# A change to a kernel

A Trainium2 kernel in raw Bass. Each change is traced through the code before it is run; then its result is given, and at the end why.

## The inputs

From the reference program:

~~~python
D_MODEL = 2048
BATCH = 1
SEQ = 256
DEPTH = 1
DEC_BATCH = 8
DEC_SEQ = 8
PAST_LEN = 256
PAGE_SIZE = 128
HEAD_DIM = 128
NSA_HEADS = 8
NSA_KV_HEADS = 2
NSA_GROUP = NSA_HEADS // NSA_KV_HEADS
CMP_LEN = 32
CMP_STRIDE = 16
SEL_BLOCK = 64
SEL_TOP_N = 16
WINDOW = 512
FORCE_BONUS = 1.0e4
MOBA_HEADS = 4
MOBA_BLOCK = 256
MOBA_TOP_K = 3
MEM_HEADS = 4
N_MEM = 256
NSA_Q_BLOCK = 64
MOBA_Q_BLOCK = 32
NSA_WIDTH = NSA_HEADS * HEAD_DIM
NSA_KV_WIDTH = NSA_KV_HEADS * HEAD_DIM
MOBA_WIDTH = MOBA_HEADS * HEAD_DIM
MEM_WIDTH = MEM_HEADS * HEAD_DIM
N_BRANCH = 3
IN_SPLITS = (NSA_WIDTH, 2 * NSA_KV_WIDTH, 2 * NSA_KV_WIDTH, 2 * NSA_KV_WIDTH, 3 * NSA_HEADS, NSA_WIDTH,
             MOBA_WIDTH, 2 * MOBA_WIDTH, MOBA_WIDTH, MEM_WIDTH, MEM_WIDTH, N_BRANCH * D_MODEL)
IN_WIDTH = sum(IN_SPLITS)
RMS_EPS = 1e-6
NEG_INF = -1e30
kernel_name = 'hybrid_nsa_moba_memory_step'
_drawn_inputs = setup_inputs
def setup_inputs(seed: int = 0) -> dict:
    key = jax.random.key(seed)
    ks = jax.random.split(key, 24)
    f32 = jnp.float32
    n_pages = PAST_LEN // PAGE_SIZE
    n_pool = (5 * DEC_BATCH * n_pages + 3) // 4
    win_rows = min(WINDOW, PAST_LEN)
    def nrm(k, shape, scale):
        return jax.random.normal(k, shape, f32) * scale
    page_table = jax.random.permutation(ks[0], n_pool)[:DEC_BATCH * n_pages].reshape(DEC_BATCH, n_pages).astype(jnp.int32)
    return {
        'x_prompt': nrm(ks[1], (BATCH, SEQ, D_MODEL), 1.0),
        'x_sample': nrm(ks[2], (DEC_BATCH, DEC_SEQ, D_MODEL), 1.0),
        'cache_cmp_kv': nrm(ks[3], (DEPTH, n_pool, PAGE_SIZE, 2, NSA_KV_HEADS, HEAD_DIM), 1.0),
        'cache_sel_kv': nrm(ks[4], (DEPTH, n_pool, PAGE_SIZE, 2, NSA_KV_HEADS, HEAD_DIM), 1.0),
        'cache_moba_kv': nrm(ks[5], (DEPTH, n_pool, PAGE_SIZE, 2, MOBA_HEADS, HEAD_DIM), 1.0),
        'cache_win_kv': nrm(ks[6], (DEPTH, DEC_BATCH, win_rows, 2, NSA_KV_HEADS, HEAD_DIM), 1.0),
        'cache_mem_kv': nrm(ks[7], (DEPTH, DEC_BATCH, N_MEM, 2, MEM_HEADS, HEAD_DIM), 1.0),
        'page_table': page_table,
        'mem_prompt': nrm(ks[8], (BATCH, N_MEM, D_MODEL), 1.0),
        'norm_g': 1.0 + nrm(ks[9], (DEPTH, D_MODEL), 0.1),
        'w_in': nrm(ks[10], (DEPTH, D_MODEL, IN_WIDTH), D_MODEL ** -0.5),
        'phi_pos': nrm(ks[11], (DEPTH, 2, CMP_LEN, HEAD_DIM), 0.1),
        'phi_w1': nrm(ks[12], (DEPTH, 2, CMP_LEN, HEAD_DIM, HEAD_DIM), (CMP_LEN * HEAD_DIM) ** -0.5),
        'phi_w2': nrm(ks[13], (DEPTH, 2, HEAD_DIM, HEAD_DIM), HEAD_DIM ** -0.5),
        'mem_norm_g': 1.0 + nrm(ks[14], (DEPTH, D_MODEL), 0.1),
        'w_mem_kv': nrm(ks[15], (DEPTH, D_MODEL, 2 * MEM_WIDTH), D_MODEL ** -0.5),
        'w_br_nsa': nrm(ks[16], (DEPTH, NSA_WIDTH, D_MODEL), NSA_WIDTH ** -0.5),
        'w_br_moba': nrm(ks[17], (DEPTH, MOBA_WIDTH, D_MODEL), MOBA_WIDTH ** -0.5),
        'w_br_mem': nrm(ks[18], (DEPTH, MEM_WIDTH, D_MODEL), MEM_WIDTH ** -0.5),
        'w_out': nrm(ks[19], (DEPTH, D_MODEL, D_MODEL), D_MODEL ** -0.5),
        'final_norm_g': 1.0 + nrm(ks[20], (D_MODEL,), 0.1),
    }
def setup_inputs(seed=0):
    import zlib
    import numpy as np
    out = dict(_drawn_inputs(seed))
    spreads = {}
    factors = {'phi_pos': 5.805}
    for name, (base, spread) in spreads.items():
        noise = np.random.default_rng([zlib.crc32(name.encode()), seed]).standard_normal(out[name].shape)
        drawn = base * np.exp(spread * noise) if base else spread * noise
        out[name] = jnp.asarray(drawn.astype(out[name].dtype))
    for name, factor in factors.items():
        out[name] = (out[name] * factor).astype(out[name].dtype)
    return out
~~~

## The kernel

This version passes the check below. Parts that the changes do not touch are left out, as marked.

~~~python
import numpy as np
import concourse.bass as bass
from concourse import mybir
from contextlib import ExitStack
P = 128
D_MODEL, SEQ, DEC_BATCH, DEC_SEQ, PAST, PAGE = 2048, 256, 8, 8, 256, 128
HD, NSA_H, GROUPS, MOBA_H, MEM_H, N_MEM = 128, 8, 2, 4, 4, 256
REP = NSA_H // GROUPS
CMP_LEN, CMP_STRIDE = 32, 16
N_CMP = SEQ // CMP_STRIDE - 1
EPS = 1e-6
NEG = -1e30
KB = D_MODEL // P
N_SMP = DEC_BATCH * DEC_SEQ
TOK = SEQ + N_SMP
HEADS = NSA_H + MOBA_H + MEM_H
PAGES = PAST // PAGE
KEYS_S = PAST + DEC_SEQ
SEQS = DEC_BATCH + 1
# ... lines 20 to 22 left out
NG = 3 * NSA_H
J_K, J_MEM, J_CMP, J_Q, J_PHI, J_V, J_Z, J_G0, J_MRG, J_OUT, J_END = 0, 4, 8, 10, 16, 20, 24, 32, 40, 64, 72
NGP = 32
f32 = mybir.dt.float32
# ... lines 27 to 31 left out
class Chain:
# ... lines 33 to 40 left out
    def add(self, ins):
# ... lines 42 to 46 left out
    def link(self, ins):
        self.wait(self.add(ins))
    def settle(self):
        self.n, self.at = self.n + self.at, 0
def build(nc, A):
    ctx = ExitStack()
    with ctx:
# ... lines 54 to 59 left out
        def at(name, shape, dt, offset):
            size = 4 * int(np.prod(shape[1:]))
            assert offset % 32 == 0 and offset + size <= LIMIT - 64, (name, offset, size)
            return nc.alloc_sbuf_tensor_at(name, shape, dt, offset=offset)
        def fixed(name, shape, dt=f32):
            t = at(name, shape, dt, top[0])
            top[0] += -(-4 * int(np.prod(shape[1:])) // 32) * 32
            return t
# ... lines 68 to 72 left out
        ident = fixed("ident", [P, P])
# ... lines 74 to 76 left out
        dist = fixed("dist", [P, 2 * SEQ])
        mask_cmp = fixed("mask_cmp", [P, 2, CMP_STRIDE])
        vis_cmp = fixed("vis_cmp", [P, 2, NSA_H])
        slopes = fixed("slopes", [P, 16])
        gate_rows = fixed("gate_rows", [P, 3, NG])
        gate_smp = fixed("gate_smp", [P, DEC_BATCH])
        gate_smpc = fixed("gate_smpc", [64, DEC_BATCH])
        pages = fixed("pages", [1, DEC_BATCH * PAGES], i32)
# ... lines 85 to 92 left out
        q_smp = fixed("q_smp", [P, DEC_BATCH, HEADS, DEC_SEQ])
        k_smp = fixed("k_smp", [P, 8, N_SMP])
        F = top[0]
        Z_, O_, Q_, K_, V_, G_ = F, F + 20480, F + 40960, F + 61440, F + 81920, F + 94208
# ... lines 97 to 104 left out
        cmp_t = at("cmp_t", [P, 2, 2 * SEQS + 1, SEQ], f32, Z_)
        q_t = at("q_t", [P, HEADS, TOK], f32, Q_)
# ... lines 107 to 116 left out
        z_t = at("z_t", [P, HEADS, TOK], f32, Z_)
        o_t = at("o_t", [P, HEADS, TOK], f32, O_)
        g0_t = at("g0_t", [P, KB, TOK], f32, Q_)
        oz_hi = at("oz_hi", [P, HEADS, TOK], f32r, Z_)
        oz_lo = at("oz_lo", [P, HEADS, TOK], f32r, O_)
# ... lines 122 to 126 left out
        p_x = fixed("p_x", [P, 2, SEQ])
        assert top[0] <= K_ + 4 * 4 * TOK
        top[0] = G_ + 4608
        pt_ab = fixed("pt_ab", [P, 2, 512])
        pt_x = fixed("pt_x", [P, 2, SEQ])
        vc_g = fixed("vc_g", [P, P])
        z_tmp = fixed("z_tmp", [P, TOK])
        p_c = at("p_c", [P, 2, P], f32, Z_ + 15 * 4 * TOK)
        top[0] = K_
        pb_nsa = fixed("pb_nsa", [P, 3 * P])
        pb_moba = fixed("pb_moba", [P, 3 * P])
        pb_mem = fixed("pb_mem", [P, N_MEM])
        o_rows = fixed("o_rows", [P, 3, P])
        kt_nsa = fixed("kt_nsa", [P, 4, KEYS_S])
        kt_moba = fixed("kt_moba", [P, 4, KEYS_S])
        kt_mem = fixed("kt_mem", [P, 4, N_MEM])
        assert top[0] <= V_
        top[0] = V_
        vs_sel = fixed("vs_sel", [P, 2, 2 * P])
        vs_win = fixed("vs_win", [P, 2, 2 * P])
        vs_moba = fixed("vs_moba", [P, 2, 4 * P])
        vs_mem = fixed("vs_mem", [P, 2, 4 * P])
        assert top[0] <= G_
        top[0] = G_
# ... lines 151 to 158 stand in the diff
        vs_new = fixed("vs_new", [P, 8 * P])
        ptb = [fixed(f"ptb{n}", [P, 3, P]) for n in range(2)]
        top[0] = used_up
        oz = fixed("oz", [P, 2, TOK])
        g12 = fixed("g12", [P, 2, 2, TOK])
        assert top[0] <= F
        top[0] = K_ + 40960
        bt = fixed("bt", [P, 3, TOK])
        top[0] = Z_
        y_t = fixed("y_t", [P, KB, TOK])
        y_out = fixed("y_out", [P, KB, TOK])
        y_sq = fixed("y_sq", [P, 2, TOK])
        y_ss = fixed("y_ss", [P, TOK])
        y_last = fixed("y_last", [P, TOK])
        y_diag = fixed("y_diag", [P, 3, P])
        bank = [ctx.enter_context(nc.psum_tensor(f"bank{n}", [P, 512], f32)) for n in range(8)]
        W, (S0, S1, S2, P0, P1, OB) = bank[:2], bank[2:]
        gate_dram = nc.dram_tensor("gate_scratch", [N_SMP, NG], f32, kind="Internal").ap()
        vnew_dram = nc.dram_tensor("vnew_scratch", [N_SMP, 8 * P], f32, kind="Internal").ap()
        def two(name):
            return [sem(f"{name}{u}") for u in range(2)]
        raw_ready, hi_ready, lo_ready, mm_done, w_free = [two(n) for n in ("raw_ready", "hi_ready", "lo_ready", "mm_done", "w_free")]
# ... lines 181 to 193 left out
        (b_staged, kt_in, vs_in, bs_ready, bvc_rdy, bmax_rdy, bexp_done, bp_ready, bpt_ready, bpt_copied, brow_ready,
         brow_copied, bo_ready, bo_copied, pad_zero, new_zero, pc_zero, pb_zero, bias_in) = [
            sem(n) for n in ("b_staged kt_in vs_in bs_ready bvc_rdy bmax_rdy bexp_done bp_ready bpt_ready bpt_copied "
                             "brow_ready brow_copied bo_ready bo_copied pad_zero new_zero pc_zero pb_zero bias_in").split()]
# ... lines 198 to 211 left out
        def _(sp):
# ... lines 213 to 247 left out
            for b in range(DEC_BATCH):
# ... lines 249 to 251 left out
            weight_tiles(J_CMP + 1 + DEC_BATCH, J_V)
# ... lines 253 to 269 left out
            def load_values(b):
# ... lines 271 to 276 left out
                sp.dma_start(vs_new[0:DEC_SEQ, :], vnew_dram[b * DEC_SEQ:(b + 1) * DEC_SEQ, :]).then_inc(vs_in, 16)
            for i in range(NSA_H):
                weight_tile(1, J_Z + i + 1)
                if i == NSA_H - 1:
                    sp.wait_ge(o_ready, NSA_H)
# ... lines 282 to 285 left out
                if i == NSA_H - 2:
                    sp.wait_ge(s_ready, 3 * NSA_H)
# ... lines 288 to 290 left out
                if i == NSA_H - 1:
                    sp.wait_ge(bs_ready, 3)
                    load_keys(1)
            for b in range(DEC_BATCH):
                weight_tile(1, J_G0 + b + 1)
                if b + 1 < DEC_BATCH:
# ... lines 297 to 299 left out
                if b + 2 < DEC_BATCH:
# ... lines 301 to 310 left out
        def _(pool):
# ... lines 312 to 317 left out
            for dst, name in ((w_phi2, "phi_w2"), (dist, "dist"), (mask_cmp, "mask_cmp"),
                              (vis_cmp, "vis_cmp"), (slopes, "slopes"), (ident, "ident")):
                pool.dma_start(dst[:], A[name]).then_inc(consts_in, 16)
            pool.wait_ge(g_rows, 2)
            pool.dma_start(gate_dram, gate_rows[64:P, 2, :]).then_inc(gate_wr, 16)
            pool.wait_ge(gate_wr, 16)
            src = gate_dram.rearrange("(b t) (h k) -> k h t b", t=DEC_SEQ, k=3)
            for k in range(3):
                for h in range(NSA_H):
                    if k == 0:
                        dst = gate_smpc[h * DEC_SEQ:(h + 1) * DEC_SEQ, :]
                    else:
                        r0 = (k - 1) * 64 + h * DEC_SEQ
                        dst = gate_smp[r0:r0 + DEC_SEQ, :]
                    with nc.allow_non_contiguous_dma(reason="few gates"):
                        pool.dma_start(dst, src[k, h]).then_inc(gate_rd, 16)
            for u in range(2):
                pool.wait_ge(mm_done[u], J_MEM + 5)
            pool.dma_start(cmp_t[:, :, 2 * SEQS, :], A["phi_pos"]).then_inc(pos_in, 16)
            for u in range(2):
                pool.wait_ge(w_free[u], J_CMP + 2 + 1)
            pool.dma_start(A["mem_out"][0:4].rearrange("t p c -> p t c"), kv_t[:, 12:16, 0:N_MEM]).then_inc(kv_out, 16)
            pool.dma_start(A["kv_out"][0:12].rearrange("t p c -> p t c"), kv_t[:, 0:12, :]).then_inc(kv_out, 16)
            for u in range(2):
                pool.wait_ge(w_free[u], J_V + 1)
            nc.gpsimd.tensor_copy(q_smp[:].rearrange("p b h t -> p h b t"), q_t[:, :, SEQ:TOK].rearrange("p h (b t) -> p h b t", t=DEC_SEQ)).then_inc(smp_saved, 1)
            nc.gpsimd.tensor_copy(k_smp[:], kv_t[:, 4:12, SEQ:TOK]).then_inc(smp_saved, 1)
# ... lines 345 to 351 stand in the diff
            pool.wait_ge(s_ready, 3 * NSA_H)
            for b in range(DEC_BATCH):
                if b:
                    pool.wait_ge(bs_ready, 3 * b)
                cols = slice(b * DEC_SEQ, (b + 1) * DEC_SEQ)
                nc.gpsimd.tensor_copy(kt_nsa[:, :, PAST:KEYS_S], k_smp[:, 0:4, cols]).then_inc(b_staged, 1)
                nc.gpsimd.tensor_copy(kt_moba[:, :, PAST:KEYS_S], k_smp[:, 4:8, cols]).then_inc(b_staged, 1)
                nc.gpsimd.tensor_copy(qb_pad[:, :, 0:DEC_SEQ], q_smp[:, b, NSA_H:HEADS, :]).then_inc(b_staged, 1)
                if b == 0:
                    pool.wait_ge(o_ready, NSA_H)
                    nc.gpsimd.memset(vs_new[:], 0.0).then_inc(new_zero, 1)
            for n in range(DEC_BATCH):
                pool.wait_ge(mm_done[1], J_MRG + 2 * n + 2)
                pool.dma_start(A["win_old"][n], A["cache_win"][n]).then_inc(win_wr, 16)
            for u in range(2):
                pool.wait_ge(mm_done[u], J_OUT + 1)
            pool.dma_start(y_t[:], A["x_t"]).then_inc(y_in, 16)
            pool.wait_ge(mrg_rdy, KB)
            nc.gpsimd.memset(y_ss[:], 0.0).then_inc(y_sums, 1)
            with pool.Fori(0, KB // 2 - 1) as k:
                for u in range(2):
                    pool.wait_ge(w_free[u], k + (J_OUT + 2))
                    nc.gpsimd.tensor_tensor(y_sq[:, u, :], one(y_t, k * 2 + u), one(y_t, k * 2 + u), ALU.mult).then_inc(y_sums, 1)
                    pool.wait_ge(y_sums, k * 4 + (2 * u + 2))
                    nc.gpsimd.tensor_tensor(y_ss[:], y_ss[:], y_sq[:, u, :], ALU.add).then_inc(y_sums, 1)
# ... lines 377 to 379 left out
            nc.gpsimd.tensor_tensor(y_ss[:], y_ss[:], y_sq[:, 0, :], ALU.add).then_inc(y_sums, 1)
            pool.wait_ge(win_wr, 16 * DEC_BATCH)
# ... lines 382 to 385 left out
        def _(act):
            def split_hi(u, j):
                act.wait_ge(raw_ready[u], j * 16 + 16)
                act.wait_ge(mm_done[u], j + 1)
                nc.scalar.activation(w_hi[:, u], raw[:, u], ACT.Copy).then_inc(hi_ready[u], 1)
# ... lines 391 to 407 left out
            for n in range(4):
                act.wait_ge(raw1_in[n], 16)
                nc.scalar.activation(w_hi[:, 1, 4 * n:4 * n + 4], raw[:, 1, 4 * n:4 * n + 4], ACT.Copy).then_inc(hi1_rdy, 1)
# ... lines 411 to 438 left out
            def turned_v(u, n, idx, m, new):
                act.wait_ge(v_turned, n + 1)
                tb = (P0, P1)[u]
                if new is not None:
                    nc.scalar.activation(v_new[64:P, bass.ds(new, 1), :].rearrange("p a c -> p (a c)"),
                                         tb[64:P, 256:384], ACT.Copy)
                nc.scalar.activation(v_rows[:, :, bass.ds(idx * P, P)],
                                     tb[:, 0:256].rearrange("p (n d) -> p n d", n=2), ACT.Copy).then_inc(v_rows_rdy, 1)
# ... lines 447 to 471 left out
            for n in range(4):
                act.wait_ge(v_raw_in[n], 16)
                nc.scalar.activation(w_hi[:, 1, 4 * n:4 * n + 4], raw[:, 1, 4 * n:4 * n + 4], ACT.Copy).then_inc(v_hi_rdy, 1)
# ... lines 475 to 511 left out
                nc.scalar.activation(z_tmp[:], z_t[:, i * 2 + u, :], ACT.Tanh, scale=0.5).then_inc(z_tanh, 1)
            prompt_exps(0)
            value_pair(3)
            for u in range(2):
                act.wait_ge(v_out[u], 16 * 7)
            for i in range(NSA_H):
                act.wait_ge(pt_ready, i * 3 + 2)
                nc.scalar.activation(pt_ab[:, 1, :], P1[:], ACT.Copy).then_inc(pt_win_copied, 1)
                z_tanh_tile(0, i)
                act.wait_ge(o_ready, i + 1)
                nc.scalar.activation(o_t[:, i, 0:SEQ], OB[:, 0:SEQ], ACT.Copy)
                nc.scalar.activation(o_t[:, i + NSA_H, 0:SEQ], OB[:, SEQ:2 * SEQ], ACT.Copy).then_inc(o_copied, 1)
                if i + 1 < NSA_H:
                    prompt_exps(i + 1)
                else:
                    sample_exps(0)
                z_tanh_tile(1, i)
            def gate0_tile(u, b):
                split_hi(u, b + (J_G0 + 1))
                act.wait_ge(w_free[u], b + (J_G0 + 2))
                nc.scalar.activation(g0_t[:, b * 2 + u, :], g0_t[:, b * 2 + u, :], ACT.Tanh, scale=0.5).then_inc(g0_rdy, 1)
            for b in range(DEC_BATCH):
                gate0_tile(0, b)
# ... lines 535 to 542 stand in the diff
                    act.wait_ge(oz_rdy, h + 1)
                    nc.scalar.activation(oz_hi[:, h, :], oz[:, h % 2, :], ACT.Copy).then_inc(oz_hi_rdy, 1)
            oz_high(0, 4)
            for k in range(KB // 2):
                for br in range(2):
                    for u in range(2):
                        split_hi(u, k * 3 + (J_MRG + br + 1))
                        act.wait_ge(w_free[u], k * 3 + (J_MRG + br + 2))
                        nc.scalar.activation(g12[:, u, br, :], g12[:, u, br, :], ACT.Tanh, scale=0.5).then_inc(g12_rdy[u], 1)
                        if k == 0 and br * 2 + u < 3:
                            oz_high(4 + 4 * (br * 2 + u), 8 + 4 * (br * 2 + u))
                for u in range(2):
                    split_hi(u, k * 3 + (J_MRG + 3))
                    act.wait_ge(mrg_rdy, k * 2 + u + 1)
                    nc.scalar.activation(mrg_hi[:, k * 2 + u, :], bt[:, 0, :], ACT.Copy).then_inc(mrg_hi_rdy, 1)
            with act.Fori(0, KB // 2 - 1) as k:
                for u in range(2):
                    split_hi(u, k + (J_OUT + 1))
            act.wait_ge(y_v, 1)
            nc.scalar.activation(st[:, 3:6], st[:, 0:3], ACT.Sqrt).then_inc(y_r, 1)
        @block.vector
        def _(dve):
            ch = Chain(dve, dve_chain)
# ... lines 566 to 575 left out
            def root_input(n, total, v_sem):
                nc.vector.tensor_scalar(rt[:, 0, 0:n], total, 1.0 / D_MODEL, EPS, ALU.mult, ALU.add).then_inc(v_sem, 1)
            def inverse_root(n, out, r_sem, count):
# ... lines 579 to 583 left out
                ch.link(nc.vector.tensor_scalar(t, t, -0.5, 1.5, ALU.mult, ALU.add))
# ... lines 585 to 600 left out
            def add_quarter(sq, n, squared, summed):
                dve.wait_ge(squared, n + 1)
                nc.vector.tensor_tensor(sq[:, 0:4], sq[:, 0:4], sq[:, 4 * n:4 * n + 4], ALU.add).then_inc(summed, 1)
                dve.wait_ge(summed, n)
            def add_last(sq, total, summed):
                nc.vector.tensor_tensor(sq[:, 0:2], sq[:, 0:2], sq[:, 2:4], ALU.add).then_inc(summed, 1)
                dve.wait_ge(summed, 4)
                nc.vector.tensor_tensor(total, sq[:, 0, :], sq[:, 1, :], ALU.add).then_inc(summed, 1)
# ... lines 609 to 639 left out
            key_banks = (W[0], W[1], S0, S1, S2, OB, W[0], W[1])
# ... lines 641 to 659 left out
            nc.vector.tensor_scalar(gate_rows[:], gate_rows[:], 0.5, 0.5, ALU.mult, ALU.add).then_inc(g_rows, 1)
# ... lines 661 to 677 left out
            for k in range(2):
                for u in range(2):
# ... lines 680 to 682 left out
                    rows = kv_t[:, 2 * k + u, 0:SEQ].rearrange("p (g n s) -> p g s n", g=PAGES, s=CMP_STRIDE)
                    nc.vector.tensor_copy(cmp_t[:, k, 2 * DEC_BATCH + u, :].rearrange("p (g s n) -> p g s n", g=PAGES, s=CMP_STRIDE),
# ... lines 685 to 703 left out
            def hidden_out(c):
                dve.wait_ge(hid_e, c + 1)
                ch.link(nc.vector.tensor_scalar(he[:, c, 0:270], he[:, c, 0:270], 0.5, 0.5, ALU.mult, ALU.add))
# ... lines 707 to 724 left out
            def prompt_softmax(i):
                slope = slopes[:, i:i + 1]
                slope_x = slopes[:, i + NSA_H:i + NSA_H + 1]
                dve.wait_ge(s_ready, i * 3 + 1)
                ch.link(nc.vector.tensor_tensor(p_c[:, :, 0:N_CMP],
                                                S0[:, 384:416].rearrange("p (q n) -> p q n", q=2)[:, :, 0:N_CMP],
                                                mask_cmp[:, :, 0:N_CMP], ALU.add))
                nc.vector.reduce_max(nmx[:, 0:2], p_c[:, :, 0:N_CMP], AX, negate=True).then_inc(max_rdy, 1)
                ch.link(nc.vector.scalar_tensor_tensor(p_sel[:], dist[:, 128:512], slope, S0[:, 0:384], ALU.mult, ALU.add))
# ... lines 734 to 736 left out
                ch.link(nc.vector.scalar_tensor_tensor(p_win[:], dist[:, 128:512], slope, S1[:, 0:384], ALU.mult, ALU.add))
# ... lines 738 to 742 left out
                if i < MOBA_H:
                    ch.link(nc.vector.scalar_tensor_tensor(p_x[:].rearrange("p q n -> p (q n)")[:, 0:384],
                                                           dist[:, 128:512], slope_x, S2[:, 0:384], ALU.mult, ALU.add))
                    nc.vector.reduce_max(nmx[:, 6:7], cross_rows(i, 0), AX, negate=True)
                    nc.vector.reduce_max(nmx[:, 7:8], cross_rows(i, 1), AX, negate=True).then_inc(max_rdy, 1)
                else:
                    ch.link(nc.vector.scalar_tensor_tensor(p_x[:].rearrange("p q n -> p (q n)"),
                                                           dist[:], slope_x, S2[:],
                                                           ALU.mult, ALU.add))
# ... lines 752 to 767 left out
            def sample_softmax(b):
                dve.wait_ge(bs_ready, b * 3 + 1)
                nc.vector.reduce_max(nmx[0:64, 1:2], S0[0:64, 272:272 + N_CMP], AX, negate=True)
                ch.link(nc.vector.tensor_tensor_reduce(out=pb_nsa[:, 0:KEYS_S], in0=S0[:, 0:KEYS_S], in1=bias_nsa[:], scale=1.0,
                                                       scalar=NEG, op0=ALU.add, op1=ALU.max, accum_out=st[:, 2:3]))
                nc.vector.tensor_scalar_mul(nmx[:, 0:1], st[:, 2:3], -1.0).then_inc(bmax_rdy, 1)
                dve.wait_ge(bs_ready, b * 3 + 2)
                ch.link(nc.vector.tensor_tensor_reduce(out=pb_moba[:, 0:KEYS_S], in0=S1[:, 0:KEYS_S], in1=bias_moba[:], scale=1.0,
                                                       scalar=NEG, op0=ALU.add, op1=ALU.max, accum_out=st[:, 3:4]))
# ... lines 777 to 800 left out
            dve.wait_ge(pc_zero, 2)
            prompt_softmax(0)
            for u in range(2):
                value_tile(u, J_V + 3, 5, TOK, inv)
            for u in range(2):
                dve.wait_ge(v_out[u], 16 * 7)
            def z_scaled(u, i):
                dve.wait_ge(mm_done[u], i + (J_Z + 2))
                ch.link(nc.vector.tensor_tensor(z_t[:, i * 2 + u, :], W[u][:, 0:TOK], inv[:], ALU.mult))
                dve.sem_inc(w_free[u], 1)
                dve.sem_inc(z_rdy, 1)
                split_lo(u, i + (J_Z + 1))
            def z_gated(u, i):
                slot = z_t[:, i * 2 + u, :]
                dve.wait_ge(z_tanh, i * 2 + (u + 1))
                nc.vector.scalar_tensor_tensor(slot, z_tmp[:], 1.0, slot, ALU.add, ALU.mult).then_inc(z_done, 1)
            for i in range(NSA_H):
                dve.wait_ge(pt_ready, i * 3 + 1)
                nc.vector.tensor_copy(pt_ab[:, 0, :], P0[:]).then_inc(pt_copied, 1)
                dve.wait_ge(pt_ready, i * 3 + 3)
                cols = 384 if i < MOBA_H else 512
                nc.vector.tensor_copy(pt_x[:].rearrange("p n q -> p (n q)")[:, 0:cols], S2[:, 0:cols]).then_inc(pt_copied, 1)
                z_scaled(0, i)
# ... lines 824 to 830 stand in the diff
                    dve.wait_ge(pb_zero, 2)
                    sample_softmax(0)
                z_gated(0, i)
                z_scaled(1, i)
                z_gated(1, i)
            def gate0_scaled(u, b):
                dve.wait_ge(mm_done[u], b + (J_G0 + 2))
                nc.vector.tensor_tensor(g0_t[:, b * 2 + u, :], W[u][:, 0:TOK], inv[:], ALU.mult).then_inc(w_free[u], 1)
            dve.wait_ge(z_done, HEADS)
            for b in range(DEC_BATCH):
                dve.wait_ge(bpt_ready, b * 3 + 1)
                nc.vector.tensor_copy(ptb[0][:].rearrange("p n c -> p (n c)"), P0[:, 0:384]).then_inc(bpt_copied, 1)
                dve.wait_ge(bpt_ready, b * 3 + 2)
                nc.vector.tensor_copy(ptb[1][:].rearrange("p n c -> p (n c)"), P1[:, 0:384]).then_inc(bpt_copied, 1)
                dve.wait_ge(bpt_ready, b * 3 + 3)
                nc.vector.tensor_copy(ptb_mem[:].rearrange("p n c -> p (n c)"), S2[:, 0:256]).then_inc(bpt_copied, 1)
                gate0_scaled(0, b)
                dve.wait_ge(brow_ready, b + 1)
                nc.vector.tensor_copy(o_rows[:].rearrange("p n c -> p (n c)"), OB[:, 0:384]).then_inc(brow_copied, 1)
# ... lines 850 to 855 stand in the diff
                for h in range(h0, h1, 2):
                    for u in range(2):
                        if h:
                            dve.wait_ge(oz_lo_rdy, h + u - 1)
                        nc.vector.scalar_tensor_tensor(oz[:, u, :], o_t[:, h + u, :], 0.5, z_t[:, h + u, :], ALU.mult,
                                                       ALU.mult).then_inc(oz_rdy, 1)
                    for u in range(2):
                        dve.wait_ge(oz_hi_rdy, h + u + 1)
# ... lines 864 to 870 stand in the diff
                    for u in range(2):
                        dve.wait_ge(mm_done[u], k * 3 + (J_MRG + br + 2))
                        nc.vector.tensor_tensor(g12[:, u, br, :], W[u][:, 0:TOK], inv[:], ALU.mult).then_inc(w_free[u], 1)
                        split_lo(u, k * 3 + (J_MRG + br + 1))
                        if k == 0 and br * 2 + u < 3:
                            oz_split(4 + 4 * (br * 2 + u), 8 + 4 * (br * 2 + u))
                for u in range(2):
                    banks = ((S0, S1, S2), (P0, P1, OB))[u]
                    dve.wait_ge(mm_done[u], k * 3 + (J_MRG + 4))
                    dve.wait_ge(g0_rdy, KB)
                    dve.wait_ge(g12_rdy[u], k * 2 + 2)
                    dve.wait_ge(mrg_lo_rdy, k * 2 + (u + 1))
                    nc.vector.scalar_tensor_tensor(bt[:, 0, :], g0_t[:, k * 2 + u, :], 1.0, banks[0][:, 0:TOK], ALU.add, ALU.mult)
                    ch.link(nc.vector.scalar_tensor_tensor(bt[:, 1, :], g12[:, u, 0, :], 1.0, banks[1][:, 0:TOK], ALU.add, ALU.mult))
                    nc.vector.scalar_tensor_tensor(bt[:, 2, :], g12[:, u, 1, :], 1.0, banks[2][:, 0:TOK], ALU.add,
                                                   ALU.mult).then_inc(w_free[u], 1)
                    ch.link(nc.vector.tensor_tensor(bt[:, 0, :], bt[:, 0, :], bt[:, 1, :], ALU.add))
                    dve.wait_ge(w_free[u], k * 3 + (J_MRG + 4))
                    nc.vector.tensor_tensor(bt[:, 0, :], bt[:, 0, :], bt[:, 2, :], ALU.add).then_inc(mrg_rdy, 1)
                    split_lo(u, k * 3 + (J_MRG + 3))
                    dve.wait_ge(mrg_hi_rdy, k * 2 + (u + 1))
                    nc.vector.tensor_tensor(mrg_lo[:, k * 2 + u, :], bt[:, 0, :], mrg_hi[:, k * 2 + u, :].bitcast(f32),
                                            ALU.subtract).then_inc(mrg_lo_rdy, 1)
            def out_block(u, k):
                dve.wait_ge(mm_done[u], k + (J_OUT + 2))
                nc.vector.scalar_tensor_tensor(one(y_t, k * 2 + u), W[u][:, 0:TOK], 0.5, one(y_t, k * 2 + u), ALU.mult,
                                               ALU.add).then_inc(w_free[u], 1)
# ... lines 898 to 906 left out
            for u in range(2):
                dve.wait_ge(mm_done[u], J_END + 1)
                nc.vector.scalar_tensor_tensor(y_t[:, KB - 2 + u, :], W[u][:, 0:TOK], 0.5, y_t[:, KB - 2 + u, :], ALU.mult,
                                               ALU.add).then_inc(w_free[u], 1)
# ... lines 911 to 914 left out
            nc.vector.tensor_scalar(v, S0[:, 0:3], 1.0 / D_MODEL, EPS, ALU.mult, ALU.add).then_inc(y_v, 1)
# ... lines 916 to 919 left out
            ch.link(nc.vector.scalar_tensor_tensor(y, t, 1.5, y, ALU.add, ALU.mult))
            for n in range(3):
                nc.vector.tensor_scalar_mul(y_diag[:, n, :], ident[:], st[:, 3 + n:4 + n]).then_inc(y_turned, 1)
# ... lines 923 to 927 left out
        def _(pe):
# ... lines 929 to 943 left out
            def turn_value(u, n, blocks):
                pe.wait_ge(v_rows_rdy, n + 1)
                for m, first in enumerate((0, P, TOK - P)[:blocks]):
                    mm = nc.tensor.transpose((P0, P1)[u][:, m * P:(m + 1) * P], v_tmp[:, u, first:first + P], ident[:])
# ... lines 948 to 976 left out
            part(1, 2, h_hi, h_lo, TOK, ALL, OB, spare=True)
# ... lines 978 to 1008 left out
            pe.wait_ge(cmp_in, 16 * PAGES * 2 * DEC_BATCH)
# ... lines 1010 to 1040 left out
            def prompt_scores(i):
                g = i // REP
                for q in range(2):
                    nc.tensor.matmul(S0[:, 384 + 16 * q:384 + 16 * q + N_CMP], q_t[:, i, q * P:(q + 1) * P],
                                     kc[:, 2 * DEC_BATCH + g, :], start=True, stop=True)
                for bk, tile_k in ((S0, g + 4), (S1, g + 6)):
                    nc.tensor.matmul(bk[:, 0:128], q_t[:, i, 0:P], kv_t[:, tile_k, 0:P], start=True, stop=True)
                    mm = nc.tensor.matmul(bk[:, 128:384], q_t[:, i, P:SEQ], kv_t[:, tile_k, 0:SEQ], start=True, stop=True)
                    if bk is S0:
                        mm.then_inc(s_ready, 1)
                if i % REP == 0:
                    mm = nc.tensor.matmul(S1[0:N_CMP, 384:512], hid[:, 1, (2 * DEC_BATCH + g) * N_CMP:(2 * DEC_BATCH + g + 1) * N_CMP],
                                          w_phi2[:, 1, :], start=True, stop=True)
                mm.then_inc(s_ready, 1)
                c1 = P if i < MOBA_H else SEQ
                if i >= MOBA_H:
                    nc.tensor.matmul(S2[:, 0:P], q_t[:, i + NSA_H, 0:P], kv_t[:, i + 8, P:SEQ], start=True, stop=True)
                nc.tensor.matmul(S2[:, c1 - P:c1], q_t[:, i + NSA_H, 0:P], kv_t[:, i + 8, 0:P], start=True, stop=True)
                nc.tensor.matmul(S2[:, c1:c1 + SEQ], q_t[:, i + NSA_H, P:SEQ], kv_t[:, i + 8, 0:SEQ],
                                 start=True, stop=True).then_inc(s_ready, 1)
            def prompt_turn(i):
                if i == 0:
                    pe.wait_ge(v_rows_rdy, 12 + 2)
                for n, (bk, p) in enumerate(((P0, p_sel), (P1, p_win))):
                    pe.wait_ge(p_ready, i * 3 + (n + 1))
                    nc.tensor.transpose(bk[:, 384:512], p_c[:, n, :], ident[:])
                    for m in range(3):
                        mm = nc.tensor.transpose(bk[:, m * P:(m + 1) * P], p[:, m * P:(m + 1) * P], ident[:])
                    mm.then_inc(pt_ready, 1)
                pe.wait_ge(p_ready, i * 3 + 3)
                if i < MOBA_H:
                    flat = p_x[:].rearrange("p q n -> p (q n)")
                    for m in range(3):
                        mm = nc.tensor.transpose(S2[:, m * P:(m + 1) * P], flat[:, m * P:(m + 1) * P], ident[:])
                else:
                    for kb in range(2):
                        for q in range(2):
                            c0 = P * (kb ^ (1 - q))
                            mm = nc.tensor.transpose(S2[:, kb * SEQ + q * P:kb * SEQ + (q + 1) * P], p_x[:, q, c0:c0 + P], ident[:])
                mm.then_inc(pt_ready, 1)
            def prompt_values(i):
# ... lines 1082 to 1087 left out
                nc.tensor.matmul(OB[:, 0:SEQ], v_rows[:, 0, g * P:(g + 1) * P], pt_sel[:, 0:SEQ], start=True, stop=False)
                nc.tensor.matmul(OB[:, P:SEQ], v_rows[:, 1, g * P:(g + 1) * P], pt_sel[:, SEQ:384], start=False, stop=False)
                nc.tensor.matmul(OB[:, 0:SEQ], v_rows[:, 0, (g + 2) * P:(g + 3) * P], pt_win[:, 0:SEQ], start=False, stop=False)
                nc.tensor.matmul(OB[:, P:SEQ], v_rows[:, 1, (g + 2) * P:(g + 3) * P], pt_win[:, SEQ:384], start=False, stop=False)
                nc.tensor.matmul(OB[:, 0:SEQ].rearrange("p (q c) -> p q c", q=2), vc_g[:], pt_c, start=False, stop=True)
                if i < MOBA_H:
                    flat = pt_x[:].rearrange("p n q -> p (n q)")
                    nc.tensor.matmul(OB[:, SEQ:2 * SEQ], v_rows[:, 0, (i + 4) * P:(i + 5) * P], flat[:, 0:SEQ], start=True, stop=False)
                    mm = nc.tensor.matmul(OB[:, SEQ + P:2 * SEQ], v_rows[:, 1, (i + 4) * P:(i + 5) * P], flat[:, SEQ:384],
                                          start=False, stop=True)
                else:
                    for kb in range(2):
                        mm = nc.tensor.matmul(OB[:, SEQ:2 * SEQ], v_rows[:, kb, (i + 4) * P:(i + 5) * P], pt_x[:, kb, :],
# ... lines 1101 to 1109 left out
                    g = n % 2
                    mm = nc.tensor.matmul(S0[32 * n:32 * n + 32, 0:KEYS_S], q_smp[:, b, REP * g:REP * g + REP, :].rearrange("p h t -> p (h t)"), kt_nsa[:, n, :],
                                          start=True, stop=True)
                mm.then_inc(bs_ready, 1)
                for h in range(MOBA_H):
                    mm = nc.tensor.matmul(S1[32 * h:32 * h + 32, 0:KEYS_S], qb_pad[:, h, :], kt_moba[:, h, :], start=True, stop=True)
                mm.then_inc(bs_ready, 1)
                for g in range(GROUPS):
                    h0 = (b * 2 + g) * N_CMP
                    nc.tensor.matmul(S2[32:32 + N_CMP, 256 + g * P:256 + (g + 1) * P], hid[:, 1, h0:h0 + N_CMP], w_phi2[:, 1, :],
                                     start=True, stop=True)
                for h in range(MEM_H):
                    mm = nc.tensor.matmul(S2[32 * h:32 * h + 32, 0:N_MEM], qb_pad[:, MOBA_H + h, :], kt_mem[:, h, :], start=True, stop=True)
                mm.then_inc(bs_ready, 1)
            def sample_turn(b):
                for n, (bk, p) in enumerate(((P0, pb_nsa), (P1, pb_moba), (S2, pb_mem))):
                    pe.wait_ge(bp_ready, b * 3 + (n + 1))
                    for m in range(3 if n < 2 else 2):
                        mm = nc.tensor.transpose(bk[:, m * P:(m + 1) * P], p[:, m * P:(m + 1) * P], ident[:])
                    mm.then_inc(bpt_ready, 1)
            def sample_values(b):
                pe.wait_ge(bpt_copied, b * 3 + 3)
                pe.wait_ge(vs_in, b * 112 + 112)
# ... lines 1133 to 1139 stand in the diff
                        r = slice(32 * n, 32 * n + 32)
                        if m < 2:
                            nc.tensor.matmul(OB[r, 0:P], ptb[0][:, m, r], vs[:, m, n % 2 * P:n % 2 * P + P], start=(m == 0), stop=False)
                        else:
                            nc.tensor.matmul(OB[r, 0:P], ptb[0][:, 2, r], vs_new[:, n * P:(n + 1) * P], start=False, stop=True)
                for m in range(3):
                    for n in range(4):
                        r = slice(32 * n, 32 * n + 32)
                        if m < 2:
                            nc.tensor.matmul(OB[r, P:2 * P], ptb[1][:, m, r], vs_moba[:, m, n * P:(n + 1) * P], start=(m == 0), stop=False)
                        else:
                            nc.tensor.matmul(OB[r, P:2 * P], ptb[1][:, 2, r], vs_new[:, (4 + n) * P:(5 + n) * P], start=False, stop=True)
                for m in range(2):
                    for n in range(4):
                        r = slice(32 * n, 32 * n + 32)
                        mm = nc.tensor.matmul(OB[r, 2 * P:3 * P], ptb_mem[:, m, r], vs_mem[:, m, n * P:(n + 1) * P],
                                              start=(m == 0), stop=(m == 1))
# ... lines 1157 to 1166 stand in the diff
            pe.wait_ge(kc_rdy, 1)
            prompt_scores(0)
            value_pair(3)
            for i in range(NSA_H):
                part(0, i + J_Z, h_hi, h_lo, TOK, PART_A)
                prompt_turn(i)
                part(0, i + J_Z, h_hi, h_lo, TOK, PART_B)
                part(0, i + J_Z, h_hi, h_lo, TOK, PART_C)
                prompt_values(i)
# ... lines 1176 to 1182 stand in the diff
                part(0, b + J_G0, h_hi, h_lo, TOK, PART_A)
                sample_turn(b)
                part(0, b + J_G0, h_hi, h_lo, TOK, PART_B)
                part(0, b + J_G0, h_hi, h_lo, TOK, PART_C)
                sample_values(b)
                if b + 1 < DEC_BATCH:
                    sample_scores(b + 1)
                part(1, b + J_G0, h_hi, h_lo, TOK, PART_A)
                sample_columns(b)
                part(1, b + J_G0, h_hi, h_lo, TOK, PART_B)
                part(1, b + J_G0, h_hi, h_lo, TOK, PART_C)
            for k in range(KB // 2):
                for br in range(2):
                    for u in range(2):
                        part(u, k * 3 + (J_MRG + br), h_hi, h_lo, TOK, ALL)
                for u in range(2):
                    banks = ((S0, S1, S2), (P0, P1, OB))[u]
                    j = k * 3 + (J_MRG + 2)
                    for bk, h0, h1 in ((banks[0], 0, 8), (banks[1], 8, 12), (banks[2], 12, 16)):
                        if k == 0 and u == 0:
                            for h in range(h0, h1, 2):
                                pe.wait_ge(oz_lo_rdy, h + 2)
# ... lines 1205 to 1223 left out
            for n, (c0, c1) in enumerate(((0, P), (P, SEQ), (SEQ, TOK))):
# ... lines 1225 to 1227 left out
def kernel(**inputs):
    import concourse.bacc as bacc
    from concourse.bass_utils import run_bass_kernel_spmd
    a = {k: np.asarray(v) for k, v in inputs.items()}
# ... lines 1232 to 1235 left out
    w_br = np.concatenate([a["w_br_nsa"][0], a["w_br_moba"][0], a["w_br_mem"][0]], 0)
# ... lines 1237 to 1240 left out
    w_q = np.concatenate([tiles(w_in, 0, 8), tiles(w_in, W_QB, 4), tiles(w_in, W_QM, 4)], 0)
    phi = a["phi_w1"][0].reshape(2, 2, CMP_STRIDE, HD, HD).transpose(0, 1, 3, 2, 4).reshape(4, P, KB * P)
    stream = np.concatenate([
        sel[:2], win[:2], mob[:4], tiles(a["w_mem_kv"][0], 0, 8), tiles(w_in, W_CMP, 4), w_q[:12],
        np.stack([w_q[12:], phi], 1).reshape(8, P, KB * P), sel[2:], win[2:], mob[4:],
# ... lines 1246 to 1251 left out
    q, s = np.arange(SEQ)[:, None], np.arange(SEQ)[None, :]
    dist = np.where(s <= q, s - q, NEG).astype(np.float32)
    dist = np.concatenate([dist[:P, P:], dist[:P, :P], dist[P:]], 1)
    ends = np.arange(N_CMP) * CMP_STRIDE + CMP_LEN - 1
    seen = ends[None, :] <= np.arange(SEQ)[:, None]
    mask_cmp = np.zeros((P, 2, CMP_STRIDE), np.float32)
    mask_cmp[:, :, :N_CMP] = np.where(seen, 0.0, NEG).reshape(2, P, N_CMP).transpose(1, 0, 2)
    vis = np.repeat(seen.any(1).astype(np.float32).reshape(2, P).T[:, :, None], NSA_H, 2)
    s_nsa = 2.0 ** (-8.0 * np.arange(1, NSA_H + 1) / NSA_H)
    s_moba = 2.0 ** (-8.0 * np.arange(1, MOBA_H + 1) / MOBA_H)
    slopes = np.tile(np.concatenate([s_nsa, s_moba, np.zeros(4)]).astype(np.float32), (P, 1))
    t, s = np.arange(DEC_SEQ)[:, None] + PAST, np.arange(KEYS_S)[None, :]
    d_smp = np.where(s <= t, s - t, NEG)
    bias_nsa = np.tile((s_nsa[:, None, None] * d_smp).reshape(64, KEYS_S), (2, 1)).astype(np.float32)
    bias_moba = np.zeros((MOBA_H, 32, KEYS_S), np.float32)
    bias_moba[:, :DEC_SEQ] = s_moba[:, None, None] * d_smp
    cmp_c, sel_c, moba_c = a["cache_cmp_kv"][0], a["cache_sel_kv"][0], a["cache_moba_kv"][0]
    win_c, mem_c = a["cache_win_kv"][0], a["cache_mem_kv"][0]
    x = np.concatenate([a["x_prompt"].reshape(SEQ, D_MODEL), a["x_sample"].reshape(N_SMP, D_MODEL)], 0)
    w_gn = np.zeros((P, KB, NGP), np.float32)
    w_gn[:, :, :NG] = w_in[:, W_GN:W_GN + NG].reshape(KB, P, NG).transpose(1, 0, 2)
    pos = np.zeros((P, 2, PAST), np.float32)
    pos[:, :, :CMP_LEN] = a["phi_pos"][0].transpose(2, 0, 1)
    host = {
        "w_gn": w_gn, "fold": np.tile(np.eye(NGP, dtype=np.float32), (P // NGP, 1)),
        "stream": stream,
        "x_t": blocks_t(x),
        "m_t": blocks_t(a["mem_prompt"].reshape(N_MEM, D_MODEL)),
        "gains": np.stack([a["norm_g"][0], a["mem_norm_g"][0], a["final_norm_g"]]).reshape(3, KB, P).transpose(2, 0, 1),
        "page_table": a["page_table"].reshape(1, -1),
        "phi_w2": a["phi_w2"][0].transpose(1, 0, 2),
        "phi_pos": pos.reshape(P, 2, PAGES, PAGE // CMP_STRIDE, CMP_STRIDE).swapaxes(3, 4).reshape(P, 2, PAST),
        "cmp_pages": cmp_c.transpose(0, 2, 4, 3, 1).reshape(n_pool, 2, HD, GROUPS, PAGE // CMP_STRIDE, CMP_STRIDE
                                                            ).swapaxes(4, 5).reshape(n_pool, 2, HD, GROUPS, PAGE),
        "sel_k": keys_t(sel_c[:, :, 0]), "sel_v": sel_c[:, :, 1].reshape(n_pool, PAGE, -1),
        "moba_k": keys_t(moba_c[:, :, 0]), "moba_v": moba_c[:, :, 1].reshape(n_pool, PAGE, -1),
        "win_k": keys_t(win_c[:, :, 0]), "win_v": win_c[:, :, 1].reshape(DEC_BATCH, 2, P, -1),
# ... lines 1289 to 1296 stand in the diff
    nc = bacc.Bacc("TRN2", target_bir_lowering=False, num_devices=1)
    A, arrays = {"n_pool": n_pool}, {}
    for name, v in host.items():
        arrays["in_" + name] = np.ascontiguousarray(v)
        A[name] = nc.dram_tensor("in_" + name, v.shape, mybir.dt.from_np(v.dtype), kind="ExternalInput").ap()
    for name, shape in out_shapes.items():
        A[name] = nc.dram_tensor("out_" + name, shape, f32, kind="ExternalOutput").ap()
    build(nc, A)
    res = run_bass_kernel_spmd(nc, [arrays], core_ids=[0]).results[0]
    y = res["out_y_out"].reshape(D_MODEL, TOK).T
    kv = res["out_kv_out"].transpose(2, 0, 1)
    mem = res["out_mem_out"].transpose(2, 0, 1)
    def pick(ks, vs):
        both = np.stack([kv[:, ks], kv[:, vs]], 1)
        return both[:SEQ][None, None], both[SEQ:].reshape(1, DEC_BATCH, DEC_SEQ, 2, -1, HD)
    cmp_p, cmp_s = pick([0, 1], [2, 3])
    sel_p, sel_s = pick([4, 5], [12, 13])
    win_p, win_s = pick([6, 7], [14, 15])
    mob_p, mob_s = pick([8, 9, 10, 11], [16, 17, 18, 19])
    win_all = np.concatenate([res["out_win_old"].reshape(1, DEC_BATCH, PAST, 2, GROUPS, HD), win_s], 2)
    out = (y[:SEQ].reshape(1, SEQ, D_MODEL), y[SEQ:].reshape(DEC_BATCH, DEC_SEQ, D_MODEL),
           cmp_p, sel_p, mob_p, win_p, np.stack([mem[:, :4], mem[:, 4:]], 1)[None, None],
           cmp_s, sel_s, mob_s, win_all)
    return tuple(np.ascontiguousarray(v) for v in out)
~~~

## The check

Each version is built for the chip and then run in the instruction-level simulator with its race detector on. The run must end, and the outputs must be finite and agree with the reference within bounds. A version can fail by a data race, a semaphore race, a deadlock, NaN or inf, wrong values, a read of memory that it has not written, or a refusal by the build. The simulator fills memory that was never written with NaN and refuses most reads of bytes that still belong to an earlier tile. The race detector takes semaphore waits and drains, with what follows from them, as order. Queue order serves between TensorE's matmuls and transposes, except in the row-tile case below; on another engine it does not order a compute instruction's write after an earlier compute instruction's read, whatever the distance. It also counts as data races, when nothing orders them, two engines on one PSUM bank and 32-partition quadrant, reads included; two matmuls from different row tiles of one tiling mode into one bank and quadrant; and two Pool instructions in which different Q7 cores both read or both write the same 16 partitions, the cores being counted from each operand's start partition. A wait on an engine's compute instruction covers its earlier compute instructions. Most reads of SBUF or PSUM bytes last written under another tensor's name are refused, padding included.

## Change 1, to the kernel above

~~~diff
--- before.py
+++ after.py
@@ -151,8 +151,7 @@
         bias_nsa = fixed("bias_nsa", [P, KEYS_S])
         bias_moba = fixed("bias_moba", [P, KEYS_S])
         qb_pad = fixed("qb_pad", [P, 8, 32])
-        pick_nsa = fixed("pick_nsa", [P, 64])
-        pick_x = fixed("pick_x", [P, 32])
+        o_win = fixed("o_win", [P, 64])
         ptb_mem = fixed("ptb_mem", [P, 2, P])
         assert top[0] <= G_ + 4608
         top[0] = G_ + 4608
@@ -345,7 +344,7 @@
             pool.wait_ge(v_rows_rdy, 12 + 2)
             pool.dma_start(vnew_dram, v_new[64:P].rearrange("p t d -> p (t d)")).then_inc(vnew_wr, 16)
             pool.wait_ge(vnew_wr, 16)
-            for dst, name in ((bias_nsa, "bias_nsa"), (bias_moba, "bias_moba"), (pick_nsa, "pick_nsa"), (pick_x, "pick_x")):
+            for dst, name in ((bias_nsa, "bias_nsa"), (bias_moba, "bias_moba")):
                 pool.dma_start(dst[:], A[name]).then_inc(bias_in, 16)
             nc.gpsimd.memset(qb_pad[:], 0.0).then_inc(pad_zero, 1)
             pool.wait_ge(pad_zero, 1)
@@ -535,8 +534,9 @@
                 if b + 1 < DEC_BATCH:
                     sample_exps(b + 1)
                 act.wait_ge(bo_ready, b + 1)
-                nc.scalar.activation(o_t[:, :, SEQ + b * DEC_SEQ:SEQ + (b + 1) * DEC_SEQ],
-                                     OB[:, 384:512].rearrange("p (h t) -> p h t", t=DEC_SEQ), ACT.Copy).then_inc(bo_copied, 1)
+                nc.scalar.activation(o_win[:], OB[:, 64:P], ACT.Copy).then_inc(bo_copied, 1)
+                nc.scalar.activation(o_t[:, NSA_H:HEADS, SEQ + b * DEC_SEQ:SEQ + (b + 1) * DEC_SEQ],
+                                     OB[:, P:3 * P].rearrange("p (h t) -> p h t", t=32)[:, :, 0:DEC_SEQ], ACT.Copy).then_inc(bo_copied, 1)
                 gate0_tile(1, b)
             def oz_high(h0, h1):
                 for h in range(h0, h1):
@@ -824,7 +824,7 @@
                 if i + 1 < NSA_H:
                     prompt_softmax(i + 1)
                 else:
-                    dve.wait_ge(bias_in, 64)
+                    dve.wait_ge(bias_in, 32)
                     dve.wait_ge(gate_rd, 24 * 16)
                     nc.vector.memset(pb_nsa[:, KEYS_S:3 * P], 0.0).then_inc(pb_zero, 1)
                     nc.vector.memset(pb_moba[:, KEYS_S:3 * P], 0.0).then_inc(pb_zero, 1)
@@ -850,6 +850,11 @@
                 split_lo(0, b + (J_G0 + 1))
                 if b + 1 < DEC_BATCH:
                     sample_softmax(b + 1)
+                dve.wait_ge(bo_ready, b + 1)
+                dve.wait_ge(bo_copied, 3 * b + 1)
+                nc.vector.tensor_tensor(o_t[:, 0:NSA_H, SEQ + b * DEC_SEQ:SEQ + (b + 1) * DEC_SEQ],
+                                        OB[:, 0:64].rearrange("p (h t) -> p h t", t=DEC_SEQ),
+                                        o_win[:].rearrange("p (h t) -> p h t", t=DEC_SEQ), ALU.add).then_inc(bo_copied, 1)
                 gate0_scaled(1, b)
                 split_lo(1, b + (J_G0 + 1))
             def oz_split(h0, h1):
@@ -864,7 +869,7 @@
                         nc.vector.tensor_tensor(oz_lo[:, h + u, :], oz[:, u, :], oz_hi[:, h + u, :].bitcast(f32),
                                                 ALU.subtract).then_inc(oz_lo_rdy, 1)
             dve.wait_ge(o_copied, NSA_H)
-            dve.wait_ge(bo_copied, DEC_BATCH)
+            dve.wait_ge(bo_copied, 3 * DEC_BATCH)
             oz_split(0, 4)
             for k in range(KB // 2):
                 for br in range(2):
@@ -1133,7 +1138,7 @@
                 pe.wait_ge(bvc_rdy, b + 1)
                 if b == 0:
                     pe.wait_ge(o_copied, NSA_H)
-                pe.wait_ge(bo_copied, b)
+                pe.wait_ge(bo_copied, 3 * b)
                 for m in range(3):
                     for n in range(4):
                         vs = (vs_sel, vs_win)[n // 2]
@@ -1157,10 +1162,9 @@
                 mm.then_inc(brow_ready, 1)
             def sample_columns(b):
                 pe.wait_ge(brow_copied, b + 1)
-                pe.wait_ge(bo_copied, b)
-                nc.tensor.matmul(OB[:, 384:448], o_rows[:, 0, :], pick_nsa[:], start=True, stop=True)
-                nc.tensor.matmul(OB[:, 448:480], o_rows[:, 1, :], pick_x[:], start=True, stop=True)
-                nc.tensor.matmul(OB[:, 480:512], o_rows[:, 2, :], pick_x[:], start=True, stop=True).then_inc(bo_ready, 1)
+                for m in range(3):
+                    mm = nc.tensor.transpose(OB[:, m * P:(m + 1) * P], o_rows[:, m, :], ident[:])
+                mm.then_inc(bo_ready, 1)
             value_pair(0)
             with pe.Fori(1, 3) as k:
                 value_pair(k)
@@ -1176,7 +1180,7 @@
                 if i + 1 < NSA_H:
                     prompt_scores(i + 1)
                 else:
-                    pe.wait_ge(bias_in, 64)
+                    pe.wait_ge(bias_in, 32)
                     sample_scores(0)
                 part(1, i + J_Z, h_hi, h_lo, TOK, ALL)
             for b in range(DEC_BATCH):
@@ -1289,8 +1293,6 @@
         "mem_k": keys_t(mem_c[:, :, 0]), "mem_v": mem_c[:, :, 1].reshape(DEC_BATCH, 2, P, -1),
         "cache_win": win_c.reshape(DEC_BATCH, PAST, -1),
         "dist": dist, "mask_cmp": mask_cmp, "vis_cmp": vis, "slopes": slopes,
-        "pick_nsa": np.tile(np.eye(64, dtype=np.float32), (2, 1)),
-        "pick_x": np.kron(np.eye(4), np.eye(32, DEC_SEQ)).astype(np.float32),
         "bias_nsa": bias_nsa, "bias_moba": bias_moba.reshape(P, KEYS_S), "ident": np.eye(P, dtype=np.float32),
     }
     out_shapes = {"y_out": (KB, P, TOK), "kv_out": (20, P, TOK), "mem_out": (8, P, N_MEM), "win_old": (DEC_BATCH, PAST, 4 * HD)}
~~~

### Trace

1. Hunks in order.
 - SBUF: `pick_nsa` (256 B) and `pick_x` (128 B) go and `o_win` [P, 64] (256 B) comes, so `ptb_mem` moves down 128 B.
 - Pool: two bias DMAs instead of four, on `bias_in`.
 - ACT: one copy becomes two. `OB[:, 64:P]` goes to `o_win`, and `OB[:, P:3 * P]` goes to `o_t` heads 8 to 15. Each increments `bo_copied`.
 - DVE: the `bias_in` wait becomes 32. A new `tensor_tensor` adds `OB[:, 0:64]` and `o_win` into `o_t` heads 0 to 7 and increments `bo_copied`. The wait before `oz_split` becomes `3 * DEC_BATCH`.
 - PE: `sample_values` waits `bo_copied` at 3b. `sample_columns` becomes three transposes into `OB[:, 0:384]`, without its own `bo_copied` wait. The `bias_in` wait becomes 32.
 - Host: `pick_nsa` and `pick_x` are removed.

2. Space and names. The area ends 128 B lower, and `assert top[0] <= G_ + 4608` stands. Does anything still use the pick tensors? The DMA tuple, both matmul operands and the host entries are all gone in the diff. `o_win` is first written by ACT under its own name over all 128 partitions and 64 columns, and DVE reads exactly that range. `ptb_mem` is written by DVE from `S2[:, 0:256]` before PE reads it.

3. `bias_in`. Two DMAs add 16 each, total 32. Both waiters, DVE before `sample_softmax(0)` and PE before `sample_scores(0)`, ask for 32, which is the full count, so both transfers have landed.

4. Values of the transposes. `o_rows[:, 0, :]` has rows 32n + 8h' + t, with n = 0, 1 the selected groups and n = 2, 3 the window groups. Transposed, column 8h + t (0 to 63) is the selected part for head h, and column 64 + 8h + t is the window part. The removed `pick_nsa`, an identity of 64 tiled twice, summed rows r and r + 64, and the new add does the same. For `o_rows[:, 1, :]`, row 32h + t lands in column 128 + 32h + t, and for memory in column 256 + 32h + t. The view `(h t)` with t=32 over 256 columns gives 8 heads, and `[:, :, 0:DEC_SEQ]` keeps 8 tokens. These fill heads 8 to 15, as `kron(eye(4), eye(32, 8))` did. The values agree.

5. Legality. The transposes are fp32, 128 by 128, and end at column 384, inside a 2 KiB bank. The DVE add has one PSUM input and one SBUF input, and the limit of one PSUM tensor input holds. Both ACT copies read PSUM and write SBUF fp32. The shapes are [128, 8, 8] on both sides of each strided copy.

6. Does PE overwrite `OB[:, 0:384]` while DVE copies the rows out? `pe.wait_ge(brow_copied, b + 1)` follows the DVE copy into `o_rows`, so that read has completed. The removed `pe.wait_ge(bo_copied, b)` protected readers of the previous columns; `sample_values(b)` already waited for 3b, earlier on the same PE queue. For b = 0 that is 0 and `o_copied` covers the prompt; for b = 3 it is 9; for b = 7 it is 21.

7. Semaphore counts. At trip b PE holds `bo_ready` back until `bo_copied` is 3b, so none of trip b's increments can come sooner. ACT's first copy makes 3b + 1, its second 3b + 2, and DVE adds one. Can the DVE wait for 3b + 1 be met by something other than the first ACT copy? ACT's queue is strict FIFO and its second increment follows the first; DVE's own increment comes after the wait. The first copy meets it. For b = 0 the threshold is 1, for b = 3 it is 10, for b = 7 it is 22. PE then asks for all three: 3, 12, and DVE finally 24 = 3 * 8. The counts close.

8. `o_win` is single. At b + 1 ACT rewrites it after `bo_ready` reaches b + 2. PE gives that only after `bo_copied` reached 3(b + 1), which includes DVE's read in trip b. Reuse is ordered.

9. Deadlock? PE runs `sample_values(b)`, `sample_scores(b + 1)`, PART_A of u = 1, then `sample_columns(b)`. DVE has run `sample_softmax(b + 1)`, which needs the scores already issued and ACT's `sample_exps(b + 1)`, and then waits for `bo_ready`. PE's transposes need `brow_copied`, given earlier by DVE. ACT's `sample_exps(b + 1)` also precedes the columns, and `gate0_tile(1, b)` on ACT and `gate0_scaled(1, b)` on DVE come after. No cycle shows.

10. Bank conflict in OB. After `bo_ready` = b + 1, three instructions read OB: ACT columns 64:128, ACT columns 128:384, and DVE columns 0:64. All cover the four quadrants of one bank. The Trainium skill's PSUM page says that any two different engines on one bank and quadrant collide, two reads at disjoint columns included. What separates DVE from ACT's first read? `dve.wait_ge(bo_copied, 3 * b + 1)` does.

11. What separates DVE from ACT's second read? At b = 0 the wait passes at 1, when only the `o_win` copy has finished. ACT is then free to start `OB[:, P:3 * P]`, and DVE to start `OB[:, 0:64]`. Order would need DVE to wait for 2 (3b + 2), or ACT to wait on DVE between its two copies. Neither is printed: the ACT instructions are adjacent, and DVE's only other wait is `bo_ready`, which precedes both. A wait on an instruction covers earlier ones, not the later copy. The pair is unordered at every b from 0 to 7; for b = 3 DVE passes at 10 while the second copy brings 11.

12. Could timing hide it? The release of DVE coincides with the start of the second ACT read, so real overlap is likely as well. The race detector goes by waits, and none exists, so the pair counts as a bank race even though the bytes are disjoint.

13. Remaining places. The writes to `o_t` are disjoint by head (0 to 7 from DVE, 8 to 15 from ACT), and `oz_split` waits for 24, so no write is missed. The next PE write of OB waits for all three reads. Parts of the areas that `o_t` overlays are left out and are not judged.

14. Weighing: values, counts, space and progress all hold. The one fault is ACT's second OB read against DVE's OB read, unordered on every schedule and first met at b = 0. The forecast is a data race, in its PSUM bank conflict form.

Verdict before the run: it fails with a data race (chance of passing: 4 in 100).

### Result

The version failed with a data race.

~~~text
PsumBankConflict: PSUM bank conflict (core 0): DVE READ(bank7) and the earlier Activation READ(bank7) both use PSUM bank 7, partitions 0-31, and nothing orders them: the earlier instruction is Activation instruction #269 and engine DVE is only synchronized with Activation instructions through #268.
Prior Instruction I-2111 : ACT Activation out=[dt.float32@o_t_96_set+2816:[[5120, 128], [320, 8], [1, 8]]] in=[dt.float32@bank7_set+128:[[512, 128], [32, 8], [1, 8]], 0, 1, 0] func=ActivationFunctionType.Copy  update:S[bo_copied]++1
Current Instruction I-3435 : DVE TensorTensor wait:S[bo_copied]>=1 out=[dt.float32@o_t_96_set+256:[[5120, 128], [320, 8], [1, 8]]] in=[dt.float32@bank7_set:[[512, 128], [1, 64]], dt.float32@o_win_124_set:[[64, 128], [1, 64]]] op=AluOpType.add  update:S[bo_copied]++1
~~~

## Trying a fix

Steps 10 and 11 found this. DVE I-3435 waits `bo_copied` >= 1, which covers only Activation #268, the `o_win` copy. Activation #269, I-2111, reads `bank7` from element 128 and brings 2. The repair makes DVE wait for that second copy, at 3b + 2.

~~~diff
--- before.py
+++ after.py
@@ -852,5 +852,5 @@
                     sample_softmax(b + 1)
                 dve.wait_ge(bo_ready, b + 1)
-                dve.wait_ge(bo_copied, 3 * b + 1)
+                dve.wait_ge(bo_copied, 3 * b + 2)
                 nc.vector.tensor_tensor(o_t[:, 0:NSA_H, SEQ + b * DEC_SEQ:SEQ + (b + 1) * DEC_SEQ],
                                         OB[:, 0:64].rearrange("p (h t) -> p h t", t=DEC_SEQ),
~~~

At 3b + 2 both ACT reads of OB have finished before the DVE add starts, and PE already waits for all three before it rewrites the bank. The total stays 24, DVE's own increment follows its wait, and ACT needs nothing from DVE between its copies, so no cycle arises. The remaining risk is a second fault behind the first, in the left-out parts or the moved area. Chance of passing: 93 in 100.

The patched version passed the check.

The pass confirms that waiting for both ACT copies orders the reads of `OB`, and that no second fault lay behind in the simulator; the patched version was not run on a chip. This cures the fault and keeps the whole change. It gives up only the overlap of the DVE add with ACT's second copy, which the bank does not allow. Step 11 names another order that would also serve: ACT waiting for DVE's add between its two copies.

## Why change 1 failed

The deciding rule is in the check's text and on the Trainium skill's PSUM page: two engines may not use one bank and 32-partition quadrant together, reads and disjoint columns included. Before the change, ACT alone read the finished columns of `OB`, in one copy, and PE's waits on `brow_copied` and `bo_copied` kept it apart from DVE's read of the rows.

On a chip the unordered reads could overlap. The PSUM page reports `PSUM_COLLISION` and mostly wrong data for ScalarE and VectorE reads colliding in one bank and quadrant. This kernel's overlap on a chip is not run.

The trace in hindsight. The forecast of the trace was right. Step 11 decided it, and step 10 supplied the bank rule. Recounted: the trace's thresholds 1, 10 and 22 become 2, 11 and 23 in the patched version, while PE's waits 0, 9 and 21 and the final 24 all hold. Steps 7 and 11, and the text before the patch, give the count that ACT's second copy brings as 3b + 2. In the failed version that is not certain: DVE's add could finish first, and the second copy would then bring 3b + 3. The patched wait makes it certain. Step 9 rested partly on left-out lines, since the body of `part` and its waits are not printed; the patched version's pass settles that doubt, and also those over values, space and the reuse of `o_win`. Step 12's likely overlap is an estimate that no run shows.

To carry over. When one engine's PSUM read is split into several instructions and another engine reads the same bank and 32-partition quadrant, check that every one of those reads is ordered before or after the other engine's read, not only the one that produces its operand. Disjoint columns do not help.
